# A change to a kernel

A Trainium2 kernel in Tile. Each change is traced through the code before it is run; then its result is given, and at the end why.

## The inputs

From the reference program:

~~~python
D_MODEL = 1024
BATCH = 1
SEQ = 256
DEPTH = 2
GRID_W = 64
CTX_LEN = 256
MLA_HEADS = 8
MLA_NOPE = 64
MLA_ROPE = 32
MLA_QK = MLA_NOPE + MLA_ROPE
MLA_V = 64
Q_LORA = 256
KV_LORA = 128
GQA_HEADS = 8
GQA_KV_HEADS = 2
GQA_GROUP = GQA_HEADS // GQA_KV_HEADS
GQA_HD = 64
N_EXPERTS = 16
N_GROUPS = 4
EXPERTS_PER_GROUP = N_EXPERTS // N_GROUPS
TOP_K = 2
FF_EXPERT = 512
FF_SHARED = 512
ROPE_THETA = 10000.0
EPS = 1e-6
Q_BLOCK = 128
IN_SIZES = (Q_LORA, KV_LORA, MLA_ROPE, GQA_HEADS * GQA_HD, GQA_KV_HEADS * GQA_HD, GQA_KV_HEADS * GQA_HD, 2 * D_MODEL)
IN_COLS = Q_LORA + KV_LORA + MLA_ROPE + GQA_HEADS * GQA_HD + 2 * GQA_KV_HEADS * GQA_HD + 2 * D_MODEL
kernel_name = 'hybrid_mla_gqa_grouped_moe_dit_block'
_drawn_inputs = setup_inputs
def setup_inputs(seed: int = 0) -> dict:
    key = jax.random.key(seed)
    ks = jax.random.split(key, 32)
    f32 = jnp.float32
    def nrm(k, shape, fan_in, mult=1.0):
        return jax.random.normal(k, shape, f32) * (mult * fan_in ** -0.5)
    def gain(k, shape):
        return 1.0 + 0.02 * jax.random.normal(k, shape, f32)
    L = DEPTH
    return {
        'x': jax.random.normal(ks[0], (BATCH, SEQ, D_MODEL), f32),
        'c': jax.random.normal(ks[1], (BATCH, D_MODEL), f32),
        'ctx': jax.random.normal(ks[2], (BATCH, CTX_LEN, D_MODEL), f32),
        'c_ctx': jax.random.normal(ks[3], (D_MODEL,), f32),
        'w_mod': nrm(ks[4], (L, D_MODEL, 6 * D_MODEL), D_MODEL, 0.5),
        'b_mod': 0.02 * jax.random.normal(ks[5], (L, 6 * D_MODEL), f32),
        'g_attn': gain(ks[6], (L, D_MODEL)),
        'g_ffn': gain(ks[7], (L, D_MODEL)),
        'w_in': nrm(ks[8], (L, D_MODEL, IN_COLS), D_MODEL),
        'g_cq': gain(ks[9], (L, Q_LORA)),
        'w_uq': nrm(ks[10], (L, Q_LORA, MLA_HEADS * MLA_QK), Q_LORA),
        'g_ckv': gain(ks[11], (L, KV_LORA)),
        'w_ukv': nrm(ks[12], (L, KV_LORA, MLA_HEADS * (MLA_NOPE + MLA_V)), KV_LORA),
        'g_qa': gain(ks[13], (L, MLA_QK)),
        'g_ka': gain(ks[14], (L, MLA_QK)),
        'g_qb': gain(ks[15], (L, GQA_HD)),
        'g_kb': gain(ks[16], (L, GQA_HD)),
        'w_oa': nrm(ks[17], (L, MLA_HEADS * MLA_V, D_MODEL), MLA_HEADS * MLA_V),
        'w_ob': nrm(ks[18], (L, GQA_HEADS * GQA_HD, D_MODEL), GQA_HEADS * GQA_HD),
        'w_out': nrm(ks[19], (L, D_MODEL, D_MODEL), D_MODEL),
        'w_router': nrm(ks[20], (D_MODEL, N_EXPERTS), D_MODEL),
        'b_router': 0.01 * jax.random.normal(ks[21], (N_EXPERTS,), f32),
        'w_e_gate': nrm(ks[22], (L, N_EXPERTS, D_MODEL, FF_EXPERT), D_MODEL),
        'w_e_up': nrm(ks[23], (L, N_EXPERTS, D_MODEL, FF_EXPERT), D_MODEL),
        'w_e_down': nrm(ks[24], (L, N_EXPERTS, FF_EXPERT, D_MODEL), FF_EXPERT),
        'w_s_gate': nrm(ks[25], (L, D_MODEL, FF_SHARED), D_MODEL),
        'w_s_up': nrm(ks[26], (L, D_MODEL, FF_SHARED), D_MODEL),
        'w_s_down': nrm(ks[27], (L, FF_SHARED, D_MODEL), FF_SHARED),
    }
def setup_inputs(seed=0):
    import zlib
    import numpy as np
    out = dict(_drawn_inputs(seed))
    spreads = {}
    factors = {'g_attn': 8.0,
     'g_cq': 8.0,
     'g_ckv': 8.0,
     'g_qa': 8.0,
     'g_ka': 8.0,
     'g_qb': 8.0,
     'g_kb': 8.0}
    for name, (base, spread) in spreads.items():
        noise = np.random.default_rng([zlib.crc32(name.encode()), seed]).standard_normal(out[name].shape)
        drawn = base * np.exp(spread * noise) if base else spread * noise
        out[name] = jnp.asarray(drawn.astype(out[name].dtype))
    for name, factor in factors.items():
        out[name] = (out[name] * factor).astype(out[name].dtype)
    return out
~~~

## The kernel

This version passes the check below. Parts that the changes do not touch are left out, as marked.

~~~python
import math
from contextlib import ExitStack
import numpy as np
import concourse.bass as bass
import concourse.tile as tile
from concourse import mybir
from concourse.masks import make_identity
F32 = mybir.dt.float32
F32R = mybir.dt.float32r
I32 = mybir.dt.int32
AF = mybir.ActivationFunctionType
ALU = mybir.AluOpType
AX = mybir.AxisListType
PSUM = bass.MemoryType.PSUM
P = 128
D = 1024
KC = D // P
SEQ = 256
CTXN = 256
DEPTH = 2
GRID_W = 64
NH = 8
NOPE = 64
ROPE = 32
QK = NOPE + ROPE
HD = 64
KVL = 128
NE = 16
NG = 4
EPG = NE // NG
FF = 512
EPS = 1e-6
SCALE_A = QK ** -0.5
SCALE_B = HD ** -0.5
SLOTS = (128, 64)
AHEAD = 3
NOROW = 4096
CH = 2048
class Stream:
    def __init__(self, tc, raw, parts=(), size=CH):
        self.nc, self.size = tc.nc, size
        self.rp = [p for p, n in raw for _ in range(n)]
        self.sp = [p for p, n in parts for _ in range(n)]
        self.nr = self.ns = 0
    def raw(self, src, kc, n):
        v = self.rp[self.nr % len(self.rp)].tile([P, CH], F32, tag="raw", name="raw")[:, :kc * n]
        self.nr += 1
        v = v.rearrange("p (k n) -> p k n", k=kc)
        self.nc.sync.dma_start(out=v, in_=src.rearrange("(k p) n -> p k n", p=P))
        return v
    def parts(self, n):
        hp, lp = self.sp[self.ns % len(self.sp)]
        self.ns += 1
        return (hp.tile([P, self.size], F32R, tag="hi", name="hi")[:, :n],
                lp.tile([P, self.size], F32R, tag="lo", name="lo")[:, :n])
    def load(self, src, kc, n):
        nc = self.nc
        v = self.raw(src, kc, n)
        st = min(kc, self.size // n)
        out = []
        for k0 in range(0, kc, st):
            h, lo = (a.rearrange("p (k n) -> p k n", k=st) for a in self.parts(st * n))
            nc.scalar.copy(out=h, in_=v[:, k0:k0 + st])
            nc.vector.tensor_tensor(out=lo, in0=v[:, k0:k0 + st], in1=h.bitcast(F32), op=ALU.subtract)
            out += [(h[:, k], lo[:, k]) for k in range(st)]
        return out
def build(tc, I, out, dbg=None):
    nc = tc.nc
    es = ExitStack()
    def pool(st, name, bufs=1, **kw):
        if kw.get("space") is None:
            kw["reuse_waits"] = "tile"
        return st.enter_context(tc.tile_pool(name=name, bufs=bufs, **kw))
# ... lines 74 to 80 left out
    TT = nc.vector.tensor_tensor
    TS = nc.vector.tensor_scalar
    GT = nc.gpsimd.tensor_tensor
    ACT = nc.scalar.activation
    def mm_bank(name="mm"):
        turn[0] = (turn[0] + 1) % 5
        return (ps if turn[0] in (1, 3) else pq).tile([P, 512], F32, tag="mm", name=name)
    def m2_bank(name="mm"):
        return ps.tile([P, 512], F32, tag="mm", name=name)
    def sc_bank(name="sc"):
        return pq.tile([P, 512], F32, tag="mm", name=name)
    def tr_bank(name="tr"):
        return pt.tile([P, 512], F32, tag="tr", name=name)
    def f(ap):
        return ap.bitcast(F32)
    def ct(shape, name, dt=F32):
        return cp.tile([P] + list(shape), dt, name=name)
# ... lines 98 to 113 left out
    iota_r = ct([P], "iota_r")
    nc.gpsimd.iota(iota_r, pattern=[[1, P]], base=0, channel_multiplier=0, allow_small_or_imprecise_dtypes=True)
# ... lines 116 to 123 left out
    xs = pool(es, "xs", side="right").tile([P, 4, D], F32, name="xs")
# ... lines 125 to 129 left out
    rows = ip.tile([P, P], F32, name="rows")
# ... lines 131 to 142 left out
    for l in range(DEPTH):
        ACT(cs32[:, l, :, 2 * l:2 * l + 2], cols[:, 0:16].rearrange("p (s k) -> p k s", s=2), AF.Silu)
    def gcol(l, k0, n):
        return cols[:, k0 + l * n:k0 + (l + 1) * n]
    TL = (512, 256)
    frows = [dp.tile([TL[l], D], F32, name=f"frows{l}") for l in range(DEPTH)]
    yrows = [dp.tile([2 * TL[l], D], F32, name=f"yrows{l}") for l in range(DEPTH)]
    NBLK = [TL[l] // SLOTS[l] for l in range(DEPTH)]
    tabd = [dp.tile([NBLK[l] - 1, NE * SLOTS[l] // P, P, 3], I32, name=f"tabd{l}") for l in range(DEPTH)]
    sgd = [dp.tile([16, P, TL[l]], F32, name=f"sgd{l}") for l in range(DEPTH)]
    sp = pool(es, "small", 2)
    rawp = (pool(es, "raw", 4), 4)
    def part_pools(st, name, n):
        return ((pool(st, "hi" + name, n), pool(st, "lo" + name, n)), n)
    xst = {}
    def mm3(o, ah, al, bh, bl, start, stop):
        nc.tensor.matmul(o, ah, bh, start=start, stop=False)
        nc.tensor.matmul(o, ah, bl, start=False, stop=False)
        nc.tensor.matmul(o, al, bh, start=False, stop=stop)
    def split(h, lo, src):
        nc.scalar.copy(out=h, in_=src)
        TT(out=lo, in0=src, in1=f(h), op=ALU.subtract)
    def rstd_of(dst, ss, n):
        TS(out=dst, in0=ss, scalar1=1.0 / n, scalar2=EPS, op0=ALU.mult, op1=ALU.add)
        GT(out=dst, in0=dst, in1=neghalf[:, :ss.shape[-1]], op=ALU.pow)
# ... lines 168 to 179 left out
    mrow = [dp.tile([4, 2, D], F32, name=f"mrow{l}") for l in range(DEPTH)]
    def put_row(l, v, src, ss):
        for s in ss:
            nc.gpsimd.dma_start(out=mrow[l][v, s].rearrange("(j f) -> j f", j=4),
                                in_=src.rearrange("(j r) f -> j r f", j=4)[:, 2 * l + s])
    def get_row(dst, l, v, s):
        nc.sync.dma_start(out=dst, in_=mrow[l][v, s:s + 1].to_broadcast([P, D]))
    def mod_piece(stm, l, i):
        box = []
        def step(k2):
            if k2 == 0:
                box.append(pm.tile([P, 256], F32, tag="md", name="md"))
                if i >= 2:
                    b = sp.tile([P, 256], F32, tag="mb", name="mb", bufs=1)
                    box.append(b)
                    nc.gpsimd.memset(b, 0.0)
                    for s in range(2):
                        nc.sync.dma_start(out=b.rearrange("(j r) f -> j r f", j=4)[:, 2 * l + s],
                                          in_=I["b_mod"][l].rearrange("(i j f) -> i j f", i=6, j=4)[i])
            w = stm.raw(I["w_mod"][l][2 * k2 * P:2 * (k2 + 1) * P, D * i:D * (i + 1)], 2, D)
            for kk in range(2):
                k = 2 * k2 + kk
                for j in range(4):
                    nc.tensor.matmul(box[0][32 * j:32 * j + 32, :], cs32[:, l, k, :], w[:, kk, 256 * j:256 * j + 256],
                                     start=k == 0, stop=k == KC - 1, tile_position=(0, 32 * j))
            if k2 == KC // 2 - 1:
                dst = modsb[:, i] if i < 2 else box[1]
                TT(out=dst, in0=box[0], in1=dst, op=ALU.add)
                if i == 4:
                    a2 = sp.tile([P, 256], F32, tag="a2", name="a2", bufs=1)
                    nc.vector.scalar_tensor_tensor(out=a2, in0=dst, scalar=1.0, in1=gfr,
                                                   op0=ALU.add, op1=ALU.mult)
                if i >= 2:
                    put_row(l, {2: 0, 4: 1, 3: 2, 5: 3}[i], a2 if i == 4 else dst, (0,) if l == DEPTH - 1 else (0, 1))
        return [lambda k2=k2: step(k2) for k2 in range(KC // 2)]
    def mod_cols(l):
        A = ct([2, KC], f"modA{l}")
        B = ct([2, KC], f"modB{l}")
        g = gcol(l, 16, 8).rearrange("p (j c) -> p j c", j=4)
        tb = tr_bank()
        for i in range(2):
            for c in range(2):
                o = (2 * i + c) * P
                nc.tensor.transpose(tb[:, o:o + P], modsb[:, i, P * c:P * c + P], ident)
        v = tb.rearrange("p (i c j q) -> p i j c q", i=2, c=2, j=4)
        for s in range(2):
            nc.vector.tensor_copy(B[:, s].rearrange("p (j c) -> p j c", j=4), v[:, 0, :, :, 2 * l + s])
            nc.vector.scalar_tensor_tensor(out=A[:, s].rearrange("p (j c) -> p j c", j=4), in0=v[:, 1, :, :, 2 * l + s],
                                           scalar=1.0, in1=g, op0=ALU.add, op1=ALU.mult)
        modA[l], modB[l] = A, B
    def stream_of(t):
        return 1 if t < 2 else 0
    def layer(l):
        last = l == DEPTH - 1
        NTQ = 2 if last else 4
        Q0 = 4 - NTQ
        T = NTQ * P
        qc = Q0 * P
        strs = (0,) if last else (0, 1)
        les = ExitStack()
        low = pool(les, f"low{l}")
        gq = low.tile([P, 2 * QK + 2 * HD], F32, name=f"gq{l}")
        for nm, o, n in (("g_qa", 0, QK), ("g_ka", QK, QK), ("g_qb", 2 * QK, HD), ("g_kb", 2 * QK + HD, HD)):
            nc.gpsimd.dma_start(out=gq[:, o:o + n], in_=I[nm][l:l + 1].to_broadcast([P, n]))
        gqa, gka = gq[:, 0:QK], gq[:, QK:2 * QK]
        gqb, gkb = gq[:, 2 * QK:2 * QK + HD], gq[:, 2 * QK + HD:]
        hc_es = ExitStack()
        hc = pool(hc_es, f"hc{l}")
        def h_tile(name, shape=(512,), dt=F32):
            n = int(np.prod(shape))
            t = hc.tile([P, 512], dt, tag="H", name=name, bufs=20)[:, :n]
            if len(shape) == 1:
                return t
            names = "abcd"[:len(shape)]
            return t.rearrange(f"p ({' '.join(names)}) -> p {' '.join(names)}", **dict(zip(names, shape)))
        def c_tile(name, dt=F32):
            return hc.tile([P, 512], dt, tag="C", name=name, bufs=6)
        def hs(shape, name):
            return hc.tile([P] + list(shape), F32, name=f"{name}{l}")
# ... lines 259 to 261 left out
        if l == 0:
            i_es.close()
            for i in (0, 1):
                for st in mod_piece(stA, 0, i):
                    st()
        ss = hs([4, 2], "ss")
        r = hs([4], "r")
        hh = sA.tile([P, KC, 512], F32R, name="hh")
        hl = sA.tile([P, KC, 512], F32R, name="hl")
        xn = {}
        for t in range(4):
            for c in range(2):
                ACT(c_tile("jk"), xs[:, t, 512 * c:512 * c + 512], AF.Square, accum_out=ss[:, t, c:c + 1])
            TT(out=ss[:, t, 0:1], in0=ss[:, t, 0:1], in1=ss[:, t, 1:2], op=ALU.add)
            rstd_of(r[:, t:t + 1], ss[:, t, 0:1], D)
            for c in range(2):
                xn[t, c] = h_tile(f"xn{t}{c}")
                TS(out=xn[t, c], in0=xs[:, t, 512 * c:512 * c + 512], scalar1=r[:, t:t + 1], scalar2=None, op0=ALU.mult)
        mod_cols(l)
        for t in range(4):
            s_ = stream_of(t)
            for c in range(2):
                tb = tr_bank()
                for k in range(4):
                    nc.tensor.transpose(tb[:, k * P:(k + 1) * P], xn[t, c][:, k * P:(k + 1) * P], ident)
                hr = c_tile("hr")
                for k in range(4):
                    kk = 4 * c + k
                    A_, B_ = modA[l][:, s_, kk:kk + 1], modB[l][:, s_, kk:kk + 1]
                    if k % 2 == 0:
                        ACT(hr[:, k * P:(k + 1) * P], tb[:, k * P:(k + 1) * P], AF.Identity, bias=B_, scale=A_)
                    else:
                        TS(out=hr[:, k * P:(k + 1) * P], in0=tb[:, k * P:(k + 1) * P], scalar1=A_, scalar2=B_,
                           op0=ALU.mult, op1=ALU.add)
                split(hh[:, 4 * c:4 * c + 4, t * P:(t + 1) * P], hl[:, 4 * c:4 * c + 4, t * P:(t + 1) * P],
                      hr.rearrange("p (k q) -> p k q", k=4))
        def proj(c0, n, tiles, evac):
            ws = [w for k0 in (0, 4) for w in stA.load(I["w_in"][l][k0 * P:(k0 + 4) * P, c0:c0 + n], 4, n)]
            for t in tiles:
                pb = mm_bank()
                for k in range(KC):
                    mm3(pb[:, :n], hh[:, k, t * P:(t + 1) * P], hl[:, k, t * P:(t + 1) * P],
                        *ws[k], k == 0, k == KC - 1)
                evac(t, pb[:, :n])
# ... lines 306 to 311 left out
        def headnorm(src, dst):
            a, d = src.shape[1:]
            sq = hc.tile([P, 512], F32, tag="sq", name="sq", bufs=1)[:, :a * d].rearrange("p (a d) -> p a d", a=a)
            GT(out=sq, in0=src, in1=src, op=ALU.mult)
            nc.vector.tensor_reduce(out=dst, in_=sq, axis=AX.X, op=ALU.add)
        def rope_apply(x, tabc, tabs):
            nh, w = x.shape[1:]
            hw = w // 4
            m = hc.tile([P, 512], F32, tag="rp", name="rp", bufs=1)[:, :nh * w].rearrange("p (h w) -> p h w", h=nh)
            m2 = hc.tile([P, 512], F32, tag="rp2", name="rp2", bufs=1)[:, :nh * w].rearrange("p (h w) -> p h w", h=nh)
            GT(out=m, in0=x, in1=tabc.unsqueeze(1).to_broadcast([P, nh, w]), op=ALU.mult)
            for a in range(2):
                for b in range(2):
                    d0 = a * 2 * hw + b * hw
                    s0 = a * 2 * hw + (1 - b) * hw
                    TT(out=m2[:, :, d0:d0 + hw], in0=x[:, :, s0:s0 + hw],
                       in1=tabs[:, d0:d0 + hw].unsqueeze(1).to_broadcast([P, nh, hw]), op=ALU.mult)
            TT(out=x, in0=m, in1=m2, op=ALU.add)
        def fold(g, off, w, name):
            hw = w // 4
            c = hs([2, w], name + "c")
            s = hs([2, w], name + "s")
            GT(out=c, in0=rope[:, :, off:off + w], in1=g.unsqueeze(1).to_broadcast([P, 2, w]), op=ALU.mult)
            for a in range(2):
                for b in range(2):
                    d0 = a * 2 * hw + b * hw
                    s0 = a * 2 * hw + (1 - b) * hw
                    GT(out=s[:, :, d0:d0 + hw], in0=rope[:, :, off + w + d0:off + w + d0 + hw],
                       in1=g[:, s0:s0 + hw].unsqueeze(1).to_broadcast([P, 2, hw]), op=ALU.mult)
            return c, s
# ... lines 342 to 347 left out
        TT(out=gkk[:, :NOPE], in0=gka[:, :NOPE], in1=gqa[:, :NOPE], op=ALU.mult)
        def flat(ap):
            return ap.rearrange("p a b -> p (a b)")
        def ev1(t, pb):
            nc.scalar.copy(out=tok1[t][:, 0:384], in_=pb[:, 0:384])
            nc.vector.tensor_copy(kr[:, t], pb[:, 384:416])
            jk = c_tile("jk")
            ACT(jk[:, :256], pb[:, 0:256], AF.Square, accum_out=ss1[:, t:t + 1])
            ACT(jk[:, 256:384], pb[:, 256:384], AF.Square, accum_out=ss1[:, 4 + t:5 + t])
        gssk, grk = hs([4, 2], "gssk"), hs([4, 2], "grk")
        gssq, grq, gnq = hs([4, 8], "gssq"), hs([4, 8], "grq"), hs([4, 8], "gnq")
        def ev3(t, pb):
            i, u = divmod(t, 2)
            nc.scalar.copy(out=kvb[i][:, u], in_=pb)
            headnorm(kvb[i][:, u, 0:128].rearrange("p (h d) -> p h d", h=2), gssk[:, t])
        def k_prep():
# ... lines 364 to 372 left out
            for g in range(2):
                tb = tr_bank()
                for t in range(4):
                    kd = hc.tile([P, 2, HD], F32, tag="kd", name="kd", bufs=2)
                    nc.gpsimd.tensor_copy(kd, kvb[t // 2][:, t % 2, g * HD:(g + 1) * HD].unsqueeze(1)
                                          .to_broadcast([P, 2, HD]))
                    nc.tensor.transpose(tb[:, t * P:(t + 1) * P], flat(kd), ident)
                kh = h_tile(f"gkh{g}", dt=F32R)
                kl = h_tile(f"gkl{g}", dt=F32R)
                split(kh, kl, tb)
                kts.append((kh, kl))
            return kts
        def ev2(t, pb):
            qb[t] = h_tile(f"qb{t}", (8, HD))
            nc.scalar.copy(out=qb[t], in_=pb.rearrange("p (h d) -> p h d", h=8))
            headnorm(qb[t], gssq[:, t])
            rstd_of(grq[:, t], gssq[:, t], HD)
            TS(out=gnq[:, t], in0=grq[:, t], scalar1=-SCALE_B, scalar2=None, op0=ALU.mult)
            TS(out=grq[:, t], in0=grq[:, t], scalar1=SCALE_B, scalar2=None, op0=ALU.mult)
            if t < 2:
                GT(out=qb[t], in0=qb[t], in1=gqb.unsqueeze(1).to_broadcast([P, 8, HD]), op=ALU.mult)
            else:
                rope_apply(qb[t], tqb[0][:, t - 2], tqb[1][:, t - 2])
        proj(0, 416, range(4), ev1)
        TS(out=ss1[:, 0:4], in0=ss1[:, 0:4], scalar1=0.5, scalar2=None, op0=ALU.mult)
        rstd_of(r1, ss1, KVL)
        cT, cTl = [], []
        for j in range(3):
            tb = tr_bank()
            for t in range(4):
                nc.tensor.transpose(tb[:, t * P:(t + 1) * P], tok1[t][:, j * P:(j + 1) * P], ident)
            cT.append(c_tile(f"cT{j}", F32R))
            cTl.append(c_tile(f"cTl{j}", F32R))
            split(cT[j], cTl[j], tb)
        proj(928, 256, range(4), ev3)
        kts = k_prep()
        proj(416, 512, range(Q0, 4), ev2)
        def wgain(src, kc, n, g, name):
            v = stA.raw(src, kc, n)
            h, lo = (a.rearrange("p (k n) -> p k n", k=kc) for a in wtiles(name, kc * n))
            for k in range(kc):
                ACT(h[:, k], v[:, k], AF.Copy, scale=g[:, k:k + 1])
                nc.vector.scalar_tensor_tensor(out=lo[:, k], in0=v[:, k], scalar=g[:, k:k + 1], in1=f(h[:, k]),
                                               op0=ALU.mult, op1=ALU.subtract)
            return h, lo
        def mla_prep(q):
# ... lines 419 to 421 left out
            ssk = sp.tile([P, 2, 4], F32, tag="ssk", name="ssk")
            ssq = sp.tile([P, 2, 4], F32, tag="ssq", name="ssq")
            rk = sp.tile([P, 2, 4], F32, tag="rk", name="rk")
            rq = sp.tile([P, 2, 4], F32, tag="rq", name="rq")
            nq = sp.tile([P, 2, 4], F32, tag="nq", name="nq")
# ... lines 427 to 469 left out
        def wtiles(name, n):
            return stA.parts(n)
        quarter = {q: mla_prep(q) for q in range(2)}
        for i4 in range(4):
            c0 = 1184 + i4 * 512
            ws = [w for k0 in (0, 4) for w in stA.load(I["w_in"][l][k0 * P:(k0 + 4) * P, c0:c0 + 512], 4, 512)]
            for j in range(4):
# ... lines 477 to 481 left out
                g = sA.tile([P, T], F32, tag="gst", name="gst", bufs=2)
# ... lines 483 to 487 left out
        oh = [op.tile([P, T], F32R, name=f"oh{i}") for i in range(8)]
        ol = [op.tile([P, T], F32R, name=f"ol{i}") for i in range(8)]
# ... lines 490 to 492 left out
        def wtiles(name, n):
            return [bp.tile([P, n], F32R, tag=name + c, name=name + c, bufs=1) for c in "hl"]
        def tiny(name, n=1):
            return sp.tile([P, n], F32, tag=name, name=name, bufs=4)
        def evac(i, o, src):
            (nc.scalar.copy if i % 2 == 0 else nc.vector.tensor_copy)(out=o, in_=src)
        def mla_pair(qa, ka, vv, rq, nq):
            kt, qt = [], []
            for h in range(2):
                for dst, src, t0, tag in ((kt, ka, 0, "kt"), (qt, qa, Q0, "qt")):
# ... lines 503 to 506 left out
                    dst.append(bp.tile([P, 512], F32, tag=tag, name=tag, bufs=4))
                    evac(h + len(qt), dst[h][:QK, :n], tb[:QK, :n])
            def qmm(j, pb, t, nkeys):
                c = (t - Q0) * P
                nc.tensor.matmul(pb, qt[j][:QK, c:c + P], kt[j][:QK, :nkeys], start=True, stop=True)
            def sel(a):
                a = a.rearrange("p i (u h) -> p (i u) h", u=2)
                return lambda j, t, n: a[:, t:t + n, j]
            return qmm, sel(rq), sel(nq), lambda j, t: vv[:, t, j]
        def gqa_pair(p_):
# ... lines 517 to 521 left out
            for j, (a, b) in enumerate(((0, 64), (64, 0))):
                q = bp.tile([P, 512], F32R, tag="qt", name="qs", bufs=4)
# ... lines 524 to 527 left out
            def qmm(j, pb, t, nkeys):
                c = (t - Q0) * P
                nc.tensor.matmul(pb, qs[j][:, c:c + P], kh[:, :nkeys], start=True, stop=False)
                nc.tensor.matmul(pb, qs[j][:, c:c + P], kl[:, :nkeys], start=False, stop=True)
            def sel(a):
                return lambda j, t, n: a[:, t:t + n, 2 * p_ + j]
            return (qmm, sel(grq), sel(gnq),
                    lambda j, t: kvb[t // 2][:, t % 2, 128 + 64 * g:192 + 64 * g])
        def probs(pair, t, n, nkeys):
            qmm, sc, nsc, vst = pair
            out_ = []
            for j in range(2):
# ... lines 540 to 546 left out
                pr = bp.tile([P, n, nkeys], F32, tag="pr", name="pr", bufs=8)
# ... lines 548 to 553 left out
        def values(pair, t, n, nkeys, prs, d):
# ... lines 555 to 557 left out
            for j in range(2):
# ... lines 559 to 563 left out
                pts.append(bp.tile([P, 512], F32, tag="pt", name="pt", bufs=4))
# ... lines 565 to 605 left out
        yhl = [[yp.tile([P, T], F32R, name=f"y{p_}{i}") for i in range(8)] for p_ in "hl"]
        gt1 = {s: yp.tile([P, D], F32, name=f"gt1{s}") for s in strs}
# ... lines 608 to 611 left out
        yh, yl = yhl
        for cg in range(2):
            wo = [stC.load(I[nm][l][:, cg * 512:(cg + 1) * 512], 4, 512) for nm in ("w_oa", "w_ob")]
            for j in range(4):
                i = cg * 4 + j
                sg = []
                for br in range(2):
                    s = mp.tile([P, T], F32, tag="sg", name="sg", bufs=4)
# ... lines 620 to 634 left out
        def bcast(name, v, s, p_):
            t = p_.tile([P, D], F32, name=f"{name}{s}")
            get_row(t, l, v, s)
            return t
        A2 = {s: bcast("A2", 1, s, ab) for s in strs}
        B2 = {s: bcast("B2", 2, s, ab) for s in strs}
        for blk in range(2):
            ws = [w for k0 in (0, 4) for w in stC.load(I["w_out"][l][k0 * P:(k0 + 4) * P, blk * 512:(blk + 1) * 512], 4, 512)]
            for t in range(Q0, 4):
# ... lines 644 to 647 left out
                tmp = yp.tile([P, 512], F32, tag="rtmp", name="rtmp", bufs=2)
# ... lines 649 to 655 left out
        NT = NTQ
# ... lines 657 to 661 left out
        fl = fT.tile([P, KC, T], F32R, name=f"fl{l}")
        fh = fT.tile([P, KC, T], F32R, name=f"fh{l}")
        def small(shape, name, dt=F32):
            return rt.tile([P] + list(shape), dt, name=name)
# ... lines 666 to 669 left out
        with ExitStack() as x_es:
            xp = pool(x_es, f"fx{l}", side="right")
            ss = xp.tile([P, 4], F32, name="ss")
            r = xp.tile([P, 4], F32, name="r")
            for t in range(NT):
                s_ = stream_of(t + Q0)
                fr = xp.tile([P, D], F32, name=f"fr{t}")
# ... lines 677 to 693 left out
        sh = shp.tile([P, 4, T], F32R, name="shh")
        sl = shp.tile([P, 4, T], F32R, name="shl")
        gt2 = fp_.tile([P, len(strs), D], F32, name="gt2")
        for s in strs:
            get_row(gt2[:, s], l, 3, s)
        pb = mm_bank("router")
# ... lines 700 to 712 left out
        TT(out=sel, in0=sc, in1=brt.unsqueeze(1).to_broadcast([P, NT, NE]), op=ALU.add)
# ... lines 714 to 716 left out
        TT(out=mxp, in0=g4[:, :, 0:2], in1=g4[:, :, 2:4], op=ALU.max)
        TT(out=mnp, in0=g4[:, :, 0:2], in1=g4[:, :, 2:4], op=ALU.min)
        top = small([NT * NG, 1], "top")
        snd = small([NT * NG, 1], "snd")
        TT(out=top, in0=mxp[:, :, 0:1], in1=mxp[:, :, 1:2], op=ALU.max)
        TT(out=snd, in0=mxp[:, :, 0:1], in1=mxp[:, :, 1:2], op=ALU.min)
        TT(out=mnp[:, :, 0:1], in0=mnp[:, :, 0:1], in1=mnp[:, :, 1:2], op=ALU.max)
        TT(out=snd, in0=snd, in1=mnp[:, :, 0:1], op=ALU.max)
        gsc = small([NT, NG], "gsc")
        TT(out=gsc.rearrange("p t (g o) -> p (t g) o", o=1), in0=top, in1=snd, op=ALU.add)
        def first_max(src, n, name):
            mx = small([NT], name + "m")
            oh_ = small([NT, n], name + "o")
            ix = small([NT], name + "i")
            nc.vector.tensor_reduce(out=mx, in_=src, axis=AX.X, op=ALU.max)
            TT(out=oh_, in0=src, in1=mx.unsqueeze(2).to_broadcast([P, NT, n]), op=ALU.is_equal)
            TS(out=oh_, in0=oh_, scalar1=-100.0, scalar2=100.0, op0=ALU.mult, op1=ALU.add)
            TT(out=oh_, in0=oh_, in1=iota_e[:, :n].unsqueeze(1).to_broadcast([P, NT, n]), op=ALU.add)
            nc.vector.tensor_reduce(out=ix, in_=oh_, axis=AX.X, op=ALU.min)
            TT(out=oh_, in0=oh_, in1=ix.unsqueeze(2).to_broadcast([P, NT, n]), op=ALU.is_equal)
            return oh_
        gm = first_max(gsc, NG, "fg")
        TS(out=gm, in0=gm, scalar1=1e30, scalar2=-1e30, op0=ALU.mult, op1=ALU.add)
        msk = small([NT, NE], "msk")
        TT(out=msk.rearrange("p t (g e) -> p (t g) e", g=NG), in0=g4,
           in1=gm.rearrange("p t g -> p (t g)").unsqueeze(2).to_broadcast([P, NT * NG, EPG]), op=ALU.add)
        A = [first_max(msk, NE, "f1")]
        m2 = small([NT, NE], "m2")
        TS(out=m2, in0=A[0], scalar1=-2e30, scalar2=None, op0=ALU.mult)
        TT(out=m2, in0=m2, in1=msk, op=ALU.add)
        A.append(first_max(m2, NE, "f2"))
        M = small([NT + 1, NE], "M")
        TT(out=M[:, :NT], in0=A[0], in1=A[1], op=ALU.add)
# ... lines 750 to 754 left out
        pb = mm_bank("pos")[:, :(NT + 1) * NE]
# ... lines 756 to 761 left out
        for r_ in range(2):
# ... lines 763 to 765 left out
        TT(out=ws_, in0=wgt[:, 0], in1=wgt[:, 1], op=ALU.add)
        nc.vector.reciprocal(ws_, ws_)
        TT(out=wgt, in0=wgt, in1=ws_.unsqueeze(1).to_broadcast([P, 2, NT]), op=ALU.mult)
        cnt = small([1], "cnt")
        nc.vector.tensor_reduce(out=cnt, in_=pos[:, NT], axis=AX.X, op=ALU.max)
        cnti = fp_.tile([P, 1], I32, name="cnti")
        nc.vector.tensor_copy(cnti, cnt)
        C = SLOTS[l]
        G = P // C
        NR = NE // G
        slot = fp_.tile([P, 2, NT], F32, name="slot")
        odd = fp_.tile([P, 2, NT], F32, name="odd")
        mov = fp_.tile([P, 2, NT, NR, 3], F32, name="mov")
        pay = small([2, NT, 3], "pay")
        for r_ in range(2):
# ... lines 781 to 785 left out
        for r_ in range(2):
# ... lines 787 to 795 left out
            TT(out=mov[:, r_], in0=hot.unsqueeze(3).to_broadcast([P, NT, NR, 3]),
               in1=pay[:, r_].unsqueeze(2).to_broadcast([P, NT, NR, 3]), op=ALU.mult)
        def table(blk, tp):
            col = tp.tile([P, 2, NT], F32, tag="col", name="col")
            TS(out=col, in0=slot, scalar1=float(-C * blk), scalar2=None, op0=ALU.add)
            if G == 2:
                for op_, x in ((ALU.is_ge, float(C)), (ALU.is_lt, 0.0)):
                    if op_ == ALU.is_ge or blk:
                        bad = tp.tile([P, 2, NT], F32, tag="bad", name="bad")
                        TS(out=bad, in0=col, scalar1=x, scalar2=1024.0, op0=op_, op1=ALU.mult)
                        TT(out=col, in0=col, in1=bad, op=ALU.add)
                TT(out=col, in0=col, in1=odd, op=ALU.add)
            pb = mm_bank("tab")[:, :NR * 3]
            ohs = []
            for i in range(2 * NT):
                r_, t = divmod(i, NT)
                ohs.append(tp.tile([P, P], F32, tag="oh", name="oh", bufs=2 * NT))
                TS(out=ohs[i], in0=iota_r, scalar1=col[:, r_, t:t + 1], scalar2=None, op0=ALU.is_equal)
            for i in range(2 * NT):
                r_, t = divmod(i, NT)
                nc.tensor.matmul(pb, ohs[i], mov[:, r_, t].rearrange("p r c -> p (r c)"), start=i == 0, stop=i == 2 * NT - 1)
            tb_ = tp.tile([P, NR, 3], I32, tag="tab", name="tab")
            v = pb.rearrange("p (r c) -> p r c", c=3)
            for c in (0, 2):
                rows_ = tp.tile([P, NR], F32, tag="rows", name="rows")
                TS(out=rows_, in0=v[:, :, c], scalar1=float(NOROW), scalar2=None, op0=ALU.add)
                nc.vector.tensor_copy(tb_[:, :, c], rows_)
            nc.vector.tensor_copy(f(tb_)[:, :, 1], v[:, :, 1])
            return tb_
        tabp = pool(mes, f"tab{l}", 2, side="right")
        for _ in range(2):
            nc.gpsimd.memset(tabp.tile([P, D], F32, tag="xg", name="xg"), 0.0)
        tab = table(0, tabp)
        with ExitStack() as x_es:
            xp = pool(x_es, f"shx{l}")
            sil = [xp.tile([P, T], F32, name=f"sil{j}") for j in range(4)]
            for wi, nm in enumerate(("w_s_gate", "w_s_up")):
                ws = [w for k0 in (0, 4) for w in stD.load(I[nm][l][k0 * P:(k0 + 4) * P, :], 4, 512)]
                for j in range(4):
                    pb = mm_bank()
                    for k in range(KC):
                        wh, wl = ws[k]
# ... lines 838 to 846 left out
        ep = pool(e_es, f"exp{l}", 2)
        stE = Stream(tc, [rawp] + raw2, [wpool] + ([] if last else [part_pools(e_es, f"E{l}", 2)]), CH // 2)
        yprev = []
        if G == 2:
            pad = [ep.tile([P, 4, P], F32R, name=f"pad{c}", bufs=1) for c in "hl"]
            for p_ in pad:
                nc.gpsimd.memset(f(p_), 0.0)
        def shared_down(blk):
            ws = stE.load(I["w_s_down"][l][:, blk * 512:(blk + 1) * 512], 4, 512)
            for t in range(NT):
                pb = m2_bank()
                for k in range(4):
                    mm3(pb, sh[:, k, t * P:(t + 1) * P], sl[:, k, t * P:(t + 1) * P], *ws[k], k == 0, k == 3)
                tm = ep.tile([P, 512], F32, tag="hs", name="tm")
                TT(out=tm, in0=pb, in1=gt2[:, stream_of(t + Q0), blk * 512:(blk + 1) * 512], op=ALU.mult)
                xv = xs[:, t + Q0, blk * 512:(blk + 1) * 512]
                GT(out=xv, in0=xv, in1=tm, op=ALU.add)
        def gather(idx):
            x_ = tabp.tile([P, D], F32, tag="xg", name="xg")
            nc.gpsimd.indirect_dma_start(out=x_[:, :], out_offset=None, in_=frows[l][:, :],
                                         in_offset=bass.IndirectOffsetOnAxis(ap=idx, axis=0),
                                         bounds_check=T - 1, oob_is_err=False)
            xt = ep.tile([P, G, KC, 2, C], F32R, tag="xt", name="xt")
            for half_ in range(2):
                tb = tr_bank()
                for k in range(4):
                    kk = half_ * 4 + k
                    nc.tensor.transpose(tb[:, k * P:(k + 1) * P], x_[:, kk * P:(kk + 1) * P], ident)
                v = tb.rearrange("p (k g s) -> p g k s", k=4, g=G)
                for g in range(G):
                    split(xt[:, g, half_ * 4:half_ * 4 + 4, 0], xt[:, g, half_ * 4:half_ * 4 + 4, 1], v[:, g])
            return xt
        def first(xt, g, src):
            ws = [w for k0 in (0, 4) for w in stE.load(src(k0), 4, 512)]
            pb = sc_bank("pgu")
            for k in range(KC):
                if G == 1:
                    mm3(pb, xt[:, 0, k, 0], xt[:, 0, k, 1], *ws[k], k == 0, k == KC - 1)
                else:
                    x2 = xt[:, g, k].rearrange("p a s -> p (a s)")
                    for i in range(2):
                        nc.tensor.matmul(pb, x2, ws[k][i], start=k == 0 and i == 0, stop=k == KC - 1 and i == 1)
            return pb
        def folded(a, o):
            for k in range(4):
                nc.tensor.matmul(o[:, k * 64:k * 64 + 64], a[:, k * P:(k + 1) * P], foldm, start=True, stop=True)
        def gate_act(pg):
            if G == 1:
                h_ = ep.tile([P, 512], F32, tag="hs", name="hs")
                ACT(h_, pg, AF.Silu)
                return h_
            gs = ep.tile([P, 512], F32, tag="hs", name="gs")
            nc.scalar.copy(out=gs, in_=pg)
            tb = tr_bank("ht")
            folded(gs, tb)
            h_ = ep.tile([P, 256], F32, tag="hf", name="hf")
            ACT(h_, tb[:, 0:256], AF.Silu)
            return h_
        def middle(h_, pu, gate_, g=0):
            tb = pm.tile([P, 512], F32, tag="md", name="ht")
            if g == 0:
                hth = ep.tile([P, 4, C], F32R, tag="hth", name="hth")
                htl = ep.tile([P, 4, C], F32R, tag="htl", name="htl")
            else:
                hth, htl = pad
            if G == 1:
                nc.vector.scalar_tensor_tensor(out=h_, in0=pu, scalar=gate_, in1=h_, op0=ALU.mult, op1=ALU.mult)
                for k in range(4):
                    nc.tensor.transpose(tb[:, k * P:(k + 1) * P], h_[:, k * P:(k + 1) * P], ident)
                split(hth, htl, tb.rearrange("p (k s) -> p k s", k=4))
                return hth, htl
            us = ep.tile([P, 512], F32, tag="us", name="us")
            nc.vector.tensor_copy(us, pu)
            folded(us, tb)
            TT(out=h_, in0=h_, in1=tb[:, 0:256], op=ALU.mult)
            split(hth[:, :, g * C:], htl[:, :, g * C:], h_.rearrange("p (k s) -> p k s", k=4))
            return hth, htl
        def second(h, g, src, yo, gate_):
            a, b_ = g * C, g * C + C
            for b in range(2):
                ws = stE.load(src(b), 4, 512)
                pb = m2_bank()
                for k in range(4):
                    wh, wl = ws[k]
                    for i, (x, w) in enumerate(((h[0], wh), (h[0], wl), (h[1], wh))):
                        nc.tensor.matmul(pb[:b_], x[:, k], w, start=k == 0 and i == 0, stop=k == 3 and i == 2)
                o = yo[a:b_, b * 512:(b + 1) * 512]
                if G == 1:
                    nc.scalar.copy(out=o, in_=pb)
                else:
                    ACT(o, pb[a:b_], AF.Copy, scale=gate_[a:b_])
        def scatter(yo, dest):
            i_ = nc.gpsimd.indirect_dma_start(
                out=yrows[l][:, :], out_offset=bass.IndirectOffsetOnAxis(ap=dest, axis=0),
                in_=yo[:, :], in_offset=None, bounds_check=2 * T - 1, oob_is_err=False)
            for p_ in yprev:
                tc.declare_no_dep(i_.ins, p_.ins, reason="every row has one writer")
            yprev.append(i_)
        def yo_tile():
            return ep.tile([P, D], F32, tag="yo", name="yo")
        def src_of(e):
            return [lambda k0: I["w_e_gate"][l, e][k0 * P:(k0 + 4) * P, :],
                    lambda k0: I["w_e_up"][l, e][k0 * P:(k0 + 4) * P, :],
                    lambda b: I["w_e_down"][l, e][:, b * 512:(b + 1) * 512]]
        if last:
            shared_down(0)
            shared_down(1)
        X = gather(tab[:, 0, 0:1])
        hg = gate_act(first(X, 0, src_of(0)[0]))
        for e in range(NE):
            r_, g = divmod(e, G)
            pu = first(X, g, src_of(e)[1])
            if g == G - 1 and e + 1 < NE:
                X = gather(tab[:, r_ + 1, 0:1])
            if g == 0:
                yo = yo_tile()
            gate_ = f(tab)[:, r_, 1:2]
            h = middle(hg, pu, gate_, g)
            if e + 1 < NE:
                hg = gate_act(first(X, (e + 1) % G, src_of(e + 1)[0]))
            second(h, g, src_of(e)[2], yo, gate_)
            if g == G - 1:
                scatter(yo, tab[:, r_, 2:3])
            if not last and e in (6, 8):
                shared_down((e - 6) // 2)
        cv = nc.values_load(cnti[0:1, 0:1], min_val=0, max_val=T)
        with tc.If(cv > C):
            nb = NBLK[l] - 1
            for b in range(nb):
                nc.sync.dma_start(out=tabd[l][b].rearrange("r p c -> p r c"), in_=table(b + 1, tabp))
            with tc.For_i(0, NR, 1) as e:
                tv = tabd[l].rearrange("b r p c -> r b p c")
                tb2 = ep.tile([P, nb, 3], I32, tag="tb2", name="tb2", bufs=1)
                for b in range(nb):
                    nc.sync.dma_start(out=tb2[:, b], in_=tv[bass.ds(e, 1), b].rearrange("o p c -> (o p) c"))
                def dyn(nm, g):
                    return I[nm][l].rearrange("(r g) k n -> g r k n", g=G)[g][bass.ds(e, 1)]
                one = lambda ap: ap.rearrange("o k n -> (o k) n")
                for b in range(nb):
                    yprev.clear()
                    X = gather(tb2[:, b, 0:1])
                    yo = yo_tile()
                    gate_ = f(tb2)[:, b, 1:2]
                    for g in range(G):
                        hg = gate_act(first(X, g, lambda k0: one(dyn("w_e_gate", g)[:, k0 * P:(k0 + 4) * P, :])))
                        pu = first(X, g, lambda k0: one(dyn("w_e_up", g)[:, k0 * P:(k0 + 4) * P, :]))
                        second(middle(hg, pu, gate_, g), g,
                               lambda b_: one(dyn("w_e_down", g)[:, :, b_ * 512:(b_ + 1) * 512]), yo, gate_)
                    scatter(yo, tb2[:, b, 2:3])
        xt2 = [ep.tile([P, 2, D], F32, tag="xt", name="y1") for _ in range(NT // 2)]
        for t in range(NT):
            y0 = (ep, tabp)[t // 2].tile([P, D], F32, tag=("yo", "xg")[t // 2], name="y0")
            y1 = xt2[t // 2][:, t % 2]
            nc.sync.dma_start(out=y0, in_=yrows[l][t * P:(t + 1) * P])
            nc.sync.dma_start(out=y1, in_=yrows[l][T + t * P:T + (t + 1) * P])
            GT(out=y0[:, 0:512], in0=y0[:, 0:512], in1=y1[:, 0:512], op=ALU.add)
            TT(out=y0[:, 512:], in0=y0[:, 512:], in1=y1[:, 512:], op=ALU.add)
            TT(out=y0, in0=y0, in1=gt2[:, stream_of(t + Q0)], op=ALU.mult)
            xv = xs[:, t + Q0]
            TT(out=xv, in0=xv, in1=y0, op=ALU.add)
            if last:
                nc.sync.dma_start(out=out[0][t * P:(t + 1) * P], in_=xv)
        e_es.close()
        w_es.close()
        mes.close()
        if dbg is not None and dbg[0] == f"xm{l}":
            for t in range(Q0, 4):
                nc.sync.dma_start(out=dbg[1][(t - Q0) * P:(t - Q0 + 1) * P, :], in_=xs[:, t])
    for l in range(DEPTH):
        layer(l)
        if dbg is not None and dbg[0][-1] == str(l):
            break
    es.close()
def rope_table():
    def ang(pos, half):
        inv = np.float32(10000.0) ** (-np.arange(0, half, 2, dtype=np.float32) / np.float32(half))
        return pos.astype(np.float32)[:, None] * inv[None, :].astype(np.float32)
    tok = np.arange(SEQ)
    row, col = tok // GRID_W, tok % GRID_W
# ... lines 1026 to 1032 left out
_INS = ['x', 'c', 'ctx', 'c_ctx', 'w_mod', 'b_mod', 'g_attn', 'g_ffn', 'w_in', 'g_cq', 'w_uq', 'g_ckv', 'w_ukv',
        'g_qa', 'g_ka', 'g_qb', 'g_kb', 'w_oa', 'w_ob', 'w_out', 'w_router', 'b_router',
        'w_e_gate', 'w_e_up', 'w_e_down', 'w_s_gate', 'w_s_up', 'w_s_down']
def kernel(**inputs):
# ... lines 1037 to 1039 left out
    arrays, I = {}, {}
    for name in _INS + ["rope_tab"]:
        a = rope_table() if name == "rope_tab" else np.ascontiguousarray(inputs[name])
        arrays[f"in_{name}_dram"] = a
        I[name] = nc.dram_tensor(f"in_{name}_dram", a.shape, mybir.dt.from_np(a.dtype), kind="ExternalInput").ap()
    out = nc.dram_tensor("out_0_dram", (1, SEQ, D), F32, kind="ExternalOutput").ap()
# ... lines 1046 to 1050 left out
~~~

## The check

Each version is built for the chip and then run in the instruction-level simulator with its race detector on. The run must end, and the outputs must be finite and agree with the reference within bounds. A version can fail by a data race, a semaphore race, a deadlock, NaN or inf, wrong values, a read of memory that it has not written, or a refusal by the build. The simulator fills memory that was never written with NaN and refuses most reads of bytes that still belong to an earlier tile. Tile gives a tile its slot at its first write; tiles of one tag take their slots in the order in which the code first writes them, while other ready work may be reordered; a deadlock over slots is found when the kernel is built. The race detector takes semaphore waits and drains, with what follows from them, as order. Queue order serves between TensorE's matmuls and transposes, except in the row-tile case below; on another engine it does not order a compute instruction's write after an earlier compute instruction's read, whatever the distance. It also counts as data races, when nothing orders them, two engines on one PSUM bank and 32-partition quadrant, reads included; two matmuls from different row tiles of one tiling mode into one bank and quadrant; and two Pool instructions in which different Q7 cores both read or both write the same 16 partitions, the cores being counted from each operand's start partition. A wait on an engine's compute instruction covers its earlier compute instructions. Most reads of SBUF or PSUM bytes last written under another tensor's name are refused, padding included.

## Change 1, to the kernel above

~~~diff
--- before.py
+++ after.py
@@ -34,6 +34,7 @@
 SCALE_B = HD ** -0.5
 SLOTS = (128, 64)
 AHEAD = 3
+FB_AT = 0
 NOROW = 4096
 CH = 2048
 class Stream:
@@ -229,6 +230,12 @@
         modA[l], modB[l] = A, B
     def stream_of(t):
         return 1 if t < 2 else 0
+    rst = ct([4, 2], "rst")
+    def row_stat(t, jk):
+        for c in range(2):
+            ACT(jk, xs[:, t, 512 * c:512 * c + 512], AF.Square, accum_out=rst[:, t, c:c + 1])
+        TT(out=rst[:, t, 0:1], in0=rst[:, t, 0:1], in1=rst[:, t, 1:2], op=ALU.add)
+        rstd_of(rst[:, t, 0:1], rst[:, t, 0:1], D)
     def layer(l):
         last = l == DEPTH - 1
         NTQ = 2 if last else 4
@@ -261,22 +268,19 @@
         stA = Stream(tc, [rawp], [part_pools(a_es, f"A{l}", 5)], CH // 2)
         if l == 0:
             i_es.close()
+            for t in range(4):
+                row_stat(t, c_tile("jk"))
             for i in (0, 1):
                 for st in mod_piece(stA, 0, i):
                     st()
-        ss = hs([4, 2], "ss")
-        r = hs([4], "r")
         hh = sA.tile([P, KC, 512], F32R, name="hh")
         hl = sA.tile([P, KC, 512], F32R, name="hl")
         xn = {}
         for t in range(4):
             for c in range(2):
-                ACT(c_tile("jk"), xs[:, t, 512 * c:512 * c + 512], AF.Square, accum_out=ss[:, t, c:c + 1])
-            TT(out=ss[:, t, 0:1], in0=ss[:, t, 0:1], in1=ss[:, t, 1:2], op=ALU.add)
-            rstd_of(r[:, t:t + 1], ss[:, t, 0:1], D)
-            for c in range(2):
                 xn[t, c] = h_tile(f"xn{t}{c}")
-                TS(out=xn[t, c], in0=xs[:, t, 512 * c:512 * c + 512], scalar1=r[:, t:t + 1], scalar2=None, op0=ALU.mult)
+                TS(out=xn[t, c], in0=xs[:, t, 512 * c:512 * c + 512], scalar1=rst[:, t, 0:1], scalar2=None,
+                   op0=ALU.mult)
         mod_cols(l)
         for t in range(4):
             s_ = stream_of(t)
@@ -394,6 +398,14 @@
             else:
                 rope_apply(qb[t], tqb[0][:, t - 2], tqb[1][:, t - 2])
         proj(0, 416, range(4), ev1)
+        if l == 0:
+            z = h_tile("zero")
+            nc.gpsimd.memset(z, 0.0)
+            for l2 in range(DEPTH):
+                n = 2 * TL[l2] // P
+                for c in range(2):
+                    nc.gpsimd.dma_start(out=yrows[l2].rearrange("(n p) d -> p n d", p=P)[:, :, 512 * c:512 * c + 512],
+                                        in_=z.unsqueeze(1).to_broadcast([P, n, 512]))
         TS(out=ss1[:, 0:4], in0=ss1[:, 0:4], scalar1=0.5, scalar2=None, op0=ALU.mult)
         rstd_of(r1, ss1, KVL)
         cT, cTl = [], []
@@ -951,9 +963,36 @@
         if last:
             shared_down(0)
             shared_down(1)
+        def fallback():
+            cv = nc.values_load(cnti[0:1, 0:1], min_val=0, max_val=T)
+            with tc.If(cv > C):
+                nb = NBLK[l] - 1
+                for b in range(nb):
+                    nc.sync.dma_start(out=tabd[l][b].rearrange("r p c -> p r c"), in_=table(b + 1, tabp))
+                with tc.For_i(0, NR, 1) as e:
+                    tv = tabd[l].rearrange("b r p c -> r b p c")
+                    tb2 = ep.tile([P, nb, 3], I32, tag="tb2", name="tb2", bufs=1)
+                    for b in range(nb):
+                        nc.sync.dma_start(out=tb2[:, b], in_=tv[bass.ds(e, 1), b].rearrange("o p c -> (o p) c"))
+                    def dyn(nm, g):
+                        return I[nm][l].rearrange("(r g) k n -> g r k n", g=G)[g][bass.ds(e, 1)]
+                    one = lambda ap: ap.rearrange("o k n -> (o k) n")
+                    for b in range(nb):
+                        yprev.clear()
+                        X = gather(tb2[:, b, 0:1])
+                        yo = yo_tile()
+                        gate_ = f(tb2)[:, b, 1:2]
+                        for g in range(G):
+                            hg = gate_act(first(X, g, lambda k0: one(dyn("w_e_gate", g)[:, k0 * P:(k0 + 4) * P, :])))
+                            pu = first(X, g, lambda k0: one(dyn("w_e_up", g)[:, k0 * P:(k0 + 4) * P, :]))
+                            second(middle(hg, pu, gate_, g), g,
+                                   lambda b_: one(dyn("w_e_down", g)[:, :, b_ * 512:(b_ + 1) * 512]), yo, gate_)
+                        scatter(yo, tb2[:, b, 2:3])
         X = gather(tab[:, 0, 0:1])
         hg = gate_act(first(X, 0, src_of(0)[0]))
         for e in range(NE):
+            if e == FB_AT:
+                fallback()
             r_, g = divmod(e, G)
             pu = first(X, g, src_of(e)[1])
             if g == G - 1 and e + 1 < NE:
@@ -965,47 +1004,40 @@
             if e + 1 < NE:
                 hg = gate_act(first(X, (e + 1) % G, src_of(e + 1)[0]))
             second(h, g, src_of(e)[2], yo, gate_)
-            if g == G - 1:
+            if g == G - 1 and r_ < NR - 1:
                 scatter(yo, tab[:, r_, 2:3])
             if not last and e in (6, 8):
                 shared_down((e - 6) // 2)
-        cv = nc.values_load(cnti[0:1, 0:1], min_val=0, max_val=T)
-        with tc.If(cv > C):
-            nb = NBLK[l] - 1
-            for b in range(nb):
-                nc.sync.dma_start(out=tabd[l][b].rearrange("r p c -> p r c"), in_=table(b + 1, tabp))
-            with tc.For_i(0, NR, 1) as e:
-                tv = tabd[l].rearrange("b r p c -> r b p c")
-                tb2 = ep.tile([P, nb, 3], I32, tag="tb2", name="tb2", bufs=1)
-                for b in range(nb):
-                    nc.sync.dma_start(out=tb2[:, b], in_=tv[bass.ds(e, 1), b].rearrange("o p c -> (o p) c"))
-                def dyn(nm, g):
-                    return I[nm][l].rearrange("(r g) k n -> g r k n", g=G)[g][bass.ds(e, 1)]
-                one = lambda ap: ap.rearrange("o k n -> (o k) n")
-                for b in range(nb):
-                    yprev.clear()
-                    X = gather(tb2[:, b, 0:1])
-                    yo = yo_tile()
-                    gate_ = f(tb2)[:, b, 1:2]
-                    for g in range(G):
-                        hg = gate_act(first(X, g, lambda k0: one(dyn("w_e_gate", g)[:, k0 * P:(k0 + 4) * P, :])))
-                        pu = first(X, g, lambda k0: one(dyn("w_e_up", g)[:, k0 * P:(k0 + 4) * P, :]))
-                        second(middle(hg, pu, gate_, g), g,
-                               lambda b_: one(dyn("w_e_down", g)[:, :, b_ * 512:(b_ + 1) * 512]), yo, gate_)
-                    scatter(yo, tb2[:, b, 2:3])
+        rowf = ep.tile([P, NT], F32, tag="rowf", name="rowf", bufs=1)
+        for t in range(NT):
+            TS(out=rowf[:, t:t + 1], in0=tab[:, NR - 1, 0:1], scalar1=float(-t * P), scalar2=None, op0=ALU.add)
         xt2 = [ep.tile([P, 2, D], F32, tag="xt", name="y1") for _ in range(NT // 2)]
         for t in range(NT):
-            y0 = (ep, tabp)[t // 2].tile([P, D], F32, tag=("yo", "xg")[t // 2], name="y0")
+            y0 = (tabp, ep)[t // 2].tile([P, D], F32, tag=("xg", "yc")[t // 2], name="y0")
             y1 = xt2[t // 2][:, t % 2]
-            nc.sync.dma_start(out=y0, in_=yrows[l][t * P:(t + 1) * P])
-            nc.sync.dma_start(out=y1, in_=yrows[l][T + t * P:T + (t + 1) * P])
-            GT(out=y0[:, 0:512], in0=y0[:, 0:512], in1=y1[:, 0:512], op=ALU.add)
-            TT(out=y0[:, 512:], in0=y0[:, 512:], in1=y1[:, 512:], op=ALU.add)
-            TT(out=y0, in0=y0, in1=gt2[:, stream_of(t + Q0)], op=ALU.mult)
+            nc.scalar.dma_start(out=y0, in_=yrows[l][t * P:(t + 1) * P])
+            nc.scalar.dma_start(out=y1, in_=yrows[l][T + t * P:T + (t + 1) * P])
+            gt = gt2[:, stream_of(t + Q0)]
             xv = xs[:, t + Q0]
+            for eng, a, b in ((GT, 0, 512), (TT, 512, D)):
+                eng(out=y0[:, a:b], in0=y0[:, a:b], in1=y1[:, a:b], op=ALU.add)
+                eng(out=y0[:, a:b], in0=y0[:, a:b], in1=gt[:, a:b], op=ALU.mult)
             TT(out=xv, in0=xv, in1=y0, op=ALU.add)
+        for t in range(NT):
+            gt = gt2[:, stream_of(t + Q0)]
+            xv = xs[:, t + Q0]
+            oh_ = tabp.tile([P, P], F32, tag="oh", name="oh", bufs=2 * NT)
+            TS(out=oh_, in0=iota_r, scalar1=rowf[:, t:t + 1], scalar2=None, op0=ALU.is_equal)
+            for c in range(2):
+                pb = mm_bank("yl")
+                nc.tensor.matmul(pb, oh_, yo[:, 512 * c:512 * c + 512], start=True, stop=True)
+                tm = ep.tile([P, 512], F32, tag="hs", name="tm")
+                TT(out=tm, in0=pb, in1=gt[:, 512 * c:512 * c + 512], op=ALU.mult)
+                (GT, TT)[c](out=xv[:, 512 * c:512 * c + 512], in0=xv[:, 512 * c:512 * c + 512], in1=tm, op=ALU.add)
             if last:
                 nc.sync.dma_start(out=out[0][t * P:(t + 1) * P], in_=xv)
+            else:
+                row_stat(t, tm)
         e_es.close()
         w_es.close()
         mes.close()
~~~

### Trace

1. The hunks, in order.
- `FB_AT = 0`: new constant.
- `rst` `[P,4,2]` in `cp` and `row_stat`: ACT Square with accumulator, DVE add, `rstd_of` in place.
- Layer 0 calls `row_stat(t, c_tile("jk"))`; `ss`, `r` are dropped; `xn` is scaled by `rst[:, t, 0:1]`.
- A zero tile of tag "H" and four GpSimd DMAs that clear `yrows[0]` and `yrows[1]`.
- The overflow block becomes `fallback()`, called at `e == 0`, after the first `gather` and `gate_act`. Its tags include "xt", "xg", "hs", "hf", "yo", "oh", "tab", "mm", "tr", "md", weight parts.
- The scatter is skipped for `r_ == NR - 1`.
- Tail: `rowf` from `tab[:, NR - 1, 0:1]`; `y0` moves to tags "xg" and new "yc"; loads on `nc.scalar`; a one-hot matmul adds the last `yo`; `row_stat(t, tm)` for the next layer.

2. `row_stat`. Both ACTs write the same `jk` with separate accumulator columns, a write-after-write on a tracked tile. Layer 0 writes all four `t` before `xn` reads them. For layer 1 the tail of layer 0 has `Q0 = 0`, so `xs[:, t]` is the `xv` just updated, and `tm` is written by ACT after its TT reader. `if last ... else row_stat(t, tm)` covers t = 0..3, so `rst` is complete for layer 1.

3. The zero fill. `n = 2*512/128 = 8` for layer 0 and 4 for layer 1; the destination `[128, n, 512]` names each element once, with 2 KiB runs, and only the source repeats. Does `z` exhaust "H" (20 slots)? Its only readers are the four DMAs, which need no other slot, so it frees without a cycle. The other "H" allocations are partly left out. The rows of the skipped round now read 0.

4. Live tiles when `fallback()` is traced, layer 0: C = 128, G = 1, NR = 16, nb = 512/128 − 1 = 3. `X = gather(tab[:, 0, 0:1])` holds one of two "xt" slots of `ep` and is read after the block by `pu = first(X, g, ...)`. `hg` is `ep.tile([P, 512], F32, tag="hs", name="hs")`, one of two, read after the block in `middle`. `tab` holds one of two "tab" slots. The names `X`, `hg`, `yo` inside `fallback` are locals, so the outer ones survive.

5. Can the block run on the slots that remain? "tab": `table(1)`, `(2)`, `(3)` each write `tb_` and DMA it to `tabd` before the next, so one slot rotates if any free slot may be taken; in the earlier version `tab` had finished with its readers before the block, so that version does not test this. "xt": b = 0 writes `xt`, both `first` calls read it, b = 1 takes it after release; the `first` calls need "mm" and weight slots only. "hs" with G = 1: `gate_act` writes `h_`, `middle` updates it in place and transposes it, then it is released; one tile at a time. For layer 1 (C = 64, G = 2, NR = 8, nb = 3) the outer `hg` is tag "hf"; inside, `h_` of "hf" is written in `gate_act` and released after the `split` in `middle`, before the next g. Each tag needs only one slot at a time, so no cycle follows from the counts. How a slot pinned across an `If` and `For_i` is handled is not visible in these lines; a build deadlock stays possible.

6. `pad`, layer 1. The fallback writes `hth[:, :, g * C:]` = columns 64..127 of `pad`, and columns 0..63 keep the memset zeros. The main loop rewrites the same columns at every odd e, so the earlier call leaves nothing behind.

7. Scatter order. The fallback scatters are ordered after the zero fill by tracking of `yrows[l]`. After tracing, `yprev` holds the block's last scatter (b = 2). The first main scatter gets `declare_no_dep` against that one only, and is still tracked against the zero fill and earlier writers. Rows differ between slot blocks, and the `If` is scheduled as a unit with a barrier at each loop back edge. Later main scatters drop their edges to each other, with one writer per row. No pair writes the same row without order.

8. Removed scatter. With it goes the wait of the tail loads on the last round; the loads still read `yrows[l]` whole after the other scatters. The `yo` of the last round now lives to the end, holding one "yo" slot, and `y0` has left that tag: `("xg", "yc")[t // 2]`. t = 0, 1 take the two "xg" slots once the gathers are transposed; t = 2, 3 take two "yc" slots, layer 0 only. In layer 0 `xt2` takes both "xt" slots after the last `X` is read at e = 15.

9. Space. "yc" adds 2 × 1024 × 4 = 8192 bytes per partition to `ep` in layer 0, with `rowf` 16 and `rst` 32 bytes; `ss`, `r` leave `hc`. Printed `ep` tags for layer 0: xt 16384, yo 8192, hs 4096, hth and htl 8192, so 36864 becomes 45056 plus small tiles. `raw` is 32768, `xs` 16384, E parts 16384, "xg" 8192, "oh" 4096, `sh`/`sl` 16384, `gt2` 8192. `raw2`, `wpool` and the lifetime of `fh`/`fl` are left out, so the total cannot be formed against the roughly 208 KiB that the Trainium skill's "SBUF — State Buffer" gives as usable. The previous tail borrowed existing tags, which suggests little slack.

10. `rowf`. `in0` is I32 and the output F32 on VectorE, converted exactly below 2^24. Column 0 is the gather index, bounded by `T - 1`; `table` adds `NOROW`, so an empty slot holds 4096. For t = 0, `rowf` = token or 4096; for t = 3, token − 384 or 3712. `is_equal` against `iota_r` (0..127) gives `oh_[slot, token_local]`, and empty slots give zero rows. The matmul contracts over slots, placing `yo[slot]` at its token; with G = 2 a token that chose both experts 14 and 15 sums two slots, as the reference needs. `yo` already carries the gate in both branches, and `tm` multiplies by `gt`.

11. Can empty slots poison the sum through 0 × NaN? Empty slots gather nothing, so `x_` keeps old bytes of an "xg" slot: the memset zeros or earlier `frows` rows, all finite, with gate 0. `yo` is fully written: G = 1 by whole copies, G = 2 by partitions 0..63 then 64..127. An fp32 matmul of 512 columns fills one bank, read by one DVE instruction with one PSUM input. GT touches SBUF only. "oh" keeps `bufs=2 * NT`.

12. Weighing. Values, races and unwritten reads close on printed lines; the riskiest new read, the skipped rows of `yrows`, is closed by the zero-fill DMAs. Two build-time risks stay open: the 8192 bytes of "yc" against an unknown total, and pinned slots across the block. Neither is shown to fail, so a pass is the likeliest single outcome, narrowly, with a refusal for space next and a slot deadlock after it.

Verdict before the run: it passes the check (chance of passing: 42 in 100).

### Result

The version deadlocked.

~~~text
DeadlockException: Deadlock detected!
Tile mb_10623 (needed by I-10624, InstMemset from kernel.py::196) is waiting for a slot of tag 'mb' (without tag= or offset=, a tile's tag is its name) of pool 'small' (bufs=1); all of that tag's slots are held by mb_10228.
Tile tab_5058 (needed by I-5030, BassTileConditionalBlock from kernel.py::968) is waiting for a slot of tag 'tab' (without tag= or offset=, a tile's tag is its name) of pool 'tab0' (bufs=2); only 1 of that tag's slots is held (by tab_4667), but this control-flow block can't start until as many are free as its body uses.
If the tiles on a line above must be live at the same time, raise bufs= for their tag or give some of them another tag.
  line 1078, in kernel: with tile.TileContext(nc, schedule_with_timeline_sim=True) as tc:
~~~

## Trying a fix

The second line names the cause: block I-5030 needs "tab" slots of `tab0` (bufs=2), and tab_4667 holds one. For layer 0 the body writes `table(1)` to `table(3)`, so it wants both slots free before it starts. tab_4667 is the outer `tab`, whose gate, index and scatter columns are read after the block, so its slot cannot come free first. Step 5's single rotating slot does not satisfy that rule. The `mb` line is likely a later piece stalled behind the block.

Calling `fallback()` inside the loop set this off, and it pins `X` ("xt") and `hg` ("hs", or "hf" in layer 1) the same way. Calling it before both are written frees those tags; a separate tag for the overflow tables frees "tab". More bufs could let the body take more slots again.

~~~diff
--- before.py
+++ after.py
@@ -35,5 +35,4 @@
 SLOTS = (128, 64)
 AHEAD = 3
-FB_AT = 0
 NOROW = 4096
 CH = 2048
@@ -827,5 +826,5 @@
                 r_, t = divmod(i, NT)
                 nc.tensor.matmul(pb, ohs[i], mov[:, r_, t].rearrange("p r c -> p (r c)"), start=i == 0, stop=i == 2 * NT - 1)
-            tb_ = tp.tile([P, NR, 3], I32, tag="tab", name="tab")
+            tb_ = tp.tile([P, NR, 3], I32, tag="tabf" if blk else "tab", name="tab")
             v = pb.rearrange("p (r c) -> p r c", c=3)
             for c in (0, 2):
@@ -989,9 +988,8 @@
                                    lambda b_: one(dyn("w_e_down", g)[:, :, b_ * 512:(b_ + 1) * 512]), yo, gate_)
                         scatter(yo, tb2[:, b, 2:3])
+        fallback()
         X = gather(tab[:, 0, 0:1])
         hg = gate_act(first(X, 0, src_of(0)[0]))
         for e in range(NE):
-            if e == FB_AT:
-                fallback()
             r_, g = divmod(e, G)
             pu = first(X, g, src_of(e)[1])
~~~

At the new call no printed tile of a tag that the block allocates from is read again afterwards: `tab` keeps "tab", and the block's tables have both slots of "tabf". The main rounds start only after the block, so no cycle through "xt", "hs" or "hf" remains. "tabf" adds two slots of 192 bytes of data per partition in layer 0 and of 96 in layer 1. The open risks are total space with "yc" and a tail fault so far hidden; a pass is likelier than not. Chance of passing: 66 in 100.

The patched version passed the check.

The run confirms that both edits together remove the deadlock; neither was run alone, and the patched version was not run on a chip. The patch cures the fault. It gives up placing the first `gather` and `gate_act` ahead of the block, and the `FB_AT` setting. "Calling `fallback()` inside the loop" is too narrow: before the loop too, `tab` is still to be read. The message names "tab" alone; that `X` and `hg` would also have held the block up is inferred from the same rule. That `mb` stalled behind the block remains a guess.

## Why change 1 failed

The rule comes from the message: a control-flow block cannot start until as many slots of a tag are free as its body uses.

What protected these lines before the change was the place of the block. It stood after the expert loop, so the last `gather` and `scatter` that read `tab` came before it, and both "tab" slots could be free. The deadlock is found at build time.

On a chip. The build stops while the instructions are being ordered, so no program exists and nothing reaches a chip.

The trace in hindsight. Step 4 listed the right tiles, and step 5 then went wrong: "one slot rotates if any free slot may be taken" became "Each tag needs only one slot at a time, so no cycle follows from the counts." It assumed that the block could start with one slot of a tag free, its tiles then taking that slot one by one as in straight-line code, although step 7 itself says the block is scheduled as a unit. Step 5 also noted that the earlier version "does not test this", so nothing closed the suspicion.

Step 12 ranked this below both a pass and a refusal for space. The patched version keeps "yc" and builds, so the refusal for space was no fault.

To carry over. When a control-flow block is added or moved, or a read of an earlier tile is added after one, list each tile written before it and read after it, and check whether the body allocates from the same tag. If it does, compare the slots left free with all that the body rotates through, not with one at a time.
